# A change to a kernel

A Trainium2 kernel in Tile for eight cores. Each change is traced through the code before it is run; then its result is given, and at the end why.

## The inputs

From the reference program:

~~~python
D_MODEL = 1024
BATCH = 1
SEQ = 256
DEPTH = 2
CTX_LEN = 256
GRID_W = 64
D_MIX = D_MODEL
RET_DIM = D_MIX // 2
DIFF_DIM = D_MIX - RET_DIM
RET_HEADS = 4
RET_HEAD_DIM = RET_DIM // RET_HEADS
DIFF_HEADS = 4
DIFF_V_HEAD = DIFF_DIM // DIFF_HEADS
DIFF_QK_HEAD = DIFF_V_HEAD // 2
D_PROJ = 4 * RET_DIM + 3 * DIFF_DIM
PROJ_SPLITS = [RET_DIM, 2 * RET_DIM, 3 * RET_DIM, 4 * RET_DIM, 4 * RET_DIM + DIFF_DIM, 4 * RET_DIM + 2 * DIFF_DIM]
CHUNK = 128
Q_BLOCK = 128
D_FF = 2816
N_EXPERTS = 8
TOP_K = 2
N_DENSE = (DEPTH + 1) // 2
N_MOE = DEPTH // 2
ROPE_BASE = 10000.0
EPS = 1e-6
kernel_name = "hymba_retnet_diffattn_moe_prefix_block"
~~~

The reference program's inputs, by name, type and shape, before any split over the cores:

~~~text
x: bfloat16 [1, 256, 1024]
c: bfloat16 [1, 1024]
ctx: bfloat16 [1, 256, 1024]
c_ctx: bfloat16 [1024]
ada_w: bfloat16 [2, 1024, 6144]
ada_b: bfloat16 [2, 6144]
norm1_g: bfloat16 [2, 1024]
norm2_g: bfloat16 [2, 1024]
w_in: bfloat16 [2, 1024, 3584]
ret_decay_fwd: bfloat16 [2, 4]
ret_decay_bwd: bfloat16 [2, 4]
ret_gn_g: bfloat16 [2, 512]
diff_qn_g: bfloat16 [2, 64]
diff_kn_g: bfloat16 [2, 64]
lam_q1: bfloat16 [2, 64]
lam_k1: bfloat16 [2, 64]
lam_q2: bfloat16 [2, 64]
lam_k2: bfloat16 [2, 64]
diff_subln_g: bfloat16 [2, 128]
w_out: bfloat16 [2, 1024, 1024]
ffn_w_gate: bfloat16 [1, 1024, 2816]
ffn_w_up: bfloat16 [1, 1024, 2816]
ffn_w_down: bfloat16 [1, 2816, 1024]
router_w: bfloat16 [1, 1024, 8]
router_b: bfloat16 [1, 8]
moe_w_gate: bfloat16 [1, 8, 1024, 2816]
moe_w_up: bfloat16 [1, 8, 1024, 2816]
moe_w_down: bfloat16 [1, 8, 2816, 1024]
~~~

## The kernel

This version passes the check below. Parts that the changes do not touch are left out, as marked.

~~~python
import math
import ml_dtypes
import numpy as np
import concourse.bass as bass
import concourse.tile as tile
from concourse import mybir
BF = mybir.dt.bfloat16
F16 = mybir.dt.float16
F32 = mybir.dt.float32
I32 = mybir.dt.int32
AF = mybir.ActivationFunctionType
OP = mybir.AluOpType
AX = mybir.AxisListType
GROUPS = [list(range(8))]
EPS = 1e-6
C0 = 128
FB = ((0, 128), (128, 128), (256, 96))
NFE = 22
def input_shard_spec():
    c8 = ("core_a", "core_b", "hbm")
    c4 = ("core_a", "core_b")
    return {
# ... lines 23 to 39 left out
    def rope(t):
        ang = np.concatenate([(t // 64)[:, None] * inv, (t % 64)[:, None] * inv], 1)
        ang = np.concatenate([ang] * 4, 1).T
        return np.cos(ang), np.sin(ang)
# ... lines 44 to 65 left out
def kernel(tc: tile.TileContext, ins: dict, outs: list) -> None:
    nc = tc.nc
    ve, sc, gp, te, sy = nc.vector, nc.scalar, nc.gpsimd, nc.tensor, nc.sync
# ... lines 69 to 73 left out
    pid = nc.partition_id([mybir.EngineType.SP, mybir.EngineType.DVE, mybir.EngineType.PE])
# ... lines 75 to 77 left out
    with ExitStack() as st:
        cst = st.enter_context(tc.sbuf_pool(name="cst", bufs=1))
# ... lines 80 to 82 left out
        big = st.enter_context(tc.sbuf_pool(name="big", bufs=1))
        class Region:
            def __init__(self, lo, hi):
                self.lo, self.hi, self.at = lo, hi, lo
            def tile(self, shape, dt, name):
                n = math.prod(shape[1:]) * mybir.dt.size(dt)
                n = -(-n // 32) * 32
                assert self.at + n <= self.hi, (name, self.at, n, self.hi)
                t = big.tile(list(shape), dt, name=name, offset=self.at)
                self.at += n
                return t
        RB = 45056
        r_wg, r_wu, r_wd = (lambda: Region(0, RB)), (lambda: Region(RB, 2 * RB)), (lambda: Region(2 * RB, 3 * RB))
        S_LO, S_MID, S_HI = 3 * RB, 3 * RB + 27648, 3 * RB + 27648 + 14336
        reg_g, reg_u, reg_d = r_wg(), r_wu(), r_wd()
        s_hi0 = Region(S_MID, S_HI)
        def psum(name, dt=F32):
            return ps.tile([128, 2048 // mybir.dt.size(dt)], dt, name=name, tag="ps")
        def bc(ap, shape):
            return ap.to_broadcast(shape)
        epsc = cst.tile([128, 1], F32, name="epsc")
        ve.memset(epsc[:], EPS)
        LNEXP, SILU = "natural_log_exp_and_others", "silu_and_others"
        loaded, users = [None], []
        NOSYNC = mybir.DependencyInfo(mybir.DependencyClass.NoSync, mybir.DependencyReason.DATA)
        def table(name):
            t = sc.preload_act_table_set(name)
            for u in users:
                tc.add_manual_dep(t.ins, u, NOSYNC, reason="table")
            users.clear()
            loaded[0] = t.ins.name
        def actv(*a, **k):
            i = sc.activation(*a, **k)
            tc.add_manual_dep(i.ins, loaded[0], NOSYNC, reason="table")
            users.append(i.ins.name)
            return i
        table(LNEXP)
        def rsqrt(out, in_, scale=1.0):
            actv(out, in_, AF.Ln, bias=epsc[: out.shape[0]], scale=scale)
            actv(out, out, AF.Exp, scale=-0.5)
        def silu_exp(out, x, t):
            ve.tensor_scalar(t, x, -80.0, None, OP.max)
            actv(t, t, AF.Exp, scale=-1.0)
            actv(t, t, AF.Ln, bias=1.0)
            actv(t, t, AF.Exp, scale=-1.0)
            ve.tensor_tensor(out, t, x, OP.mult)
        SYNC = mybir.DependencyInfo(mybir.DependencyClass.Sync, mybir.DependencyReason.DATA)
        loads = {}
        def after(anchor, *starts):
            loads.setdefault(anchor, []).extend(starts)
        def reached(anchor, inst):
            for s in loads.pop(anchor, []):
                tc.add_manual_dep(s().ins, inst.ins.name, SYNC, reason=anchor)
        identb = cst.tile([128, 128], BF, name="identb")
        sy.dma_start(out=identb[:], in_=d_bf[:, :])
        rowa = cst.tile([28, 128], BF, name="rowa")
        rowb = cst.tile([40, 128], BF, name="rowb")
        sy.dma_start(out=rowa[12:20, :], in_=ins["c"][0, :].rearrange("(k p) -> k p", p=128))
        sy.dma_start(out=rowa[20:28, :], in_=ins["c_ctx"][:].rearrange("(k p) -> k p", p=128))
        sy.dma_start(out=rowa[0:12, :], in_=ins["ada_b"][:, :].rearrange("l (i p) -> (l i) p", p=128))
        ada0 = reg_u.tile([128, 8, 768], BF, "ada0")
        xn = reg_u.tile([128, 8, 512], F32, "xn")
        u_mark = reg_u.at
        xrow = reg_u.tile([128, 4, 1024], BF, "xrow")
        for xc, n in ((0, "x"), (1, "ctx")):
            sy.dma_start(out=xrow[:, 2 * xc : 2 * xc + 2, :], in_=ins[n][0].rearrange("(b p) d -> p b d", p=128))
        adaw = [ada0, reg_g.tile([128, 8, 768], BF, "ada1")]
        def load_ada(l, k):
            return sy.dma_start(
                out=adaw[l][:, k : k + 2, :],
                in_=ins["ada_w"][l, 128 * k : 128 * k + 256, :].rearrange("(k p) f -> p k f", p=128),
            )
        for k in range(0, 8, 2):
            load_ada(0, k)
        pcc = cst.tile([128, 272], F32, name="pcc")
# ... lines 158 to 160 left out
        dec = cst.tile([128, 4], BF, name="dec")
        for i, n in ((0, "ret_decay_fwd"), (2, "ret_decay_bwd")):
            sy.dma_start(out=dec[:, i : i + 2], in_=ins[n][:, :].rearrange("l o -> (l o)").partition_broadcast(128))
        f32c = cst.tile([128, 896], F32, name="f32c")
        sy.dma_start(out=f32c[:], in_=d_f32[:, 0:896])
        f32n = s_hi0.tile([128, 512], F32, "f32n")
# ... lines 167 to 172 left out
        f16c = cst.tile([128, 512], F16, name="f16c")
        sy.dma_start(out=f16c[:], in_=d_f16[:, :])
        ident, blk64, tri, ones16 = (f16c[:, 128 * i : 128 * i + 128] for i in range(4))
        rtmp = Region(S_LO, S_MID)
        lamv = rtmp.tile([128, 4, 2, 64], BF, "lamv")
# ... lines 178 to 183 left out
        rbt = cst.tile([128, 8], BF, name="rbt")
        rwt = cst.tile([128, 8, 8], BF, name="rwt")
        win, wout = [], []
        for l in range(2):
            reg = (reg_g, reg_d)[l]
            win.append(reg.tile([128, 8, 7, 128], BF, f"win{l}"))
            wout.append(reg.tile([128, 8, 1024], BF, f"wout{l}"))
        def load_win(l, k):
            v = ins["w_in"][l].rearrange("(k p) (g h c) -> h k p g c", p=128, g=7, h=4)
            return sy.dma_start(out=win[l][:, k], in_=v[bass.ds(head, 1), k].rearrange("o p g c -> (o p) g c"))
        def load_wout(l, k):
            return sy.dma_start(
                out=wout[l][:, k : k + 2],
                in_=ins["w_out"][l, 128 * k : 128 * k + 256, :].rearrange("(k p) f -> p k f", p=128),
            )
        d_mark = reg_d.at
        wfg = reg_d.tile([128, 8, 352], BF, "wfg")
        wfu = reg_d.tile([128, 8, 352], BF, "wfu")
        wfd = s_hi0.tile([128, 3, 1024], BF, "wfd")
        def load_ffn(dst, n, k):
            return sy.dma_start(out=dst[:, k : k + 4], in_=ins[n][0, 128 * k : 128 * k + 512, :].rearrange("(k p) f -> p k f", p=128))
        def load_wfd(i):
            f0, fn = FB[i]
            return sy.dma_start(out=wfd[:fn, i, :], in_=ins["ffn_w_down"][0, f0 : f0 + fn, :])
        def load_router():
            sy.dma_start(out=rbt[:], in_=ins["router_b"][0, :].partition_broadcast(128))
            return sy.dma_start(out=rwt[:], in_=ins["router_w"][0].rearrange("(k p) e -> p k e", p=128))
        ru, rg_, rd = r_wu(), r_wg(), r_wd()
        NP = NFE // 2
        wu, wg, wd = [None] * NP, [None] * NP, [None] * NP
        def load_gu(dst, reg, n, f):
            dst[f] = reg.tile([128, 8, 256], BF, f"{n}{f}")
            return sy.dma_start(out=dst[f][:], in_=ins[n][0, 0, :, 256 * f : 256 * f + 256].rearrange("(k p) f -> p k f", p=128))
        def load_wd(f):
            wd[f] = rd.tile([128, 2, 1024], BF, f"wd{f}")
            return sy.dma_start(out=wd[f][:], in_=ins["moe_w_down"][0, 0, 256 * f : 256 * f + 256, :].rearrange("(f p) d -> p f d", p=128))
# ... lines 220 to 234 left out
        cola = cst.tile([128, 28], F32, name="cola")
        ve.tensor_copy(cola[:], tpa[:, 0:28])
        th = cst.tile([128, 16], F32, name="th")
        sil = cst.tile([128, 16], F32, name="sil")
        silu_exp(sil[:], cola[:, 12:28], th[:])
        silc = cst.tile([128, 8, 2], F16, name="silc")
        ve.tensor_copy(silc[:].rearrange("p k v -> p v k"), sil[:].rearrange("p (v k) -> p v k", v=2))
        modt = [None, None]
        def gather(src, shape, dt, name, reg=None):
            sh = [shape[0], 8] + list(shape[1:])
            dst = reg.tile(sh, dt, name) if reg else act.tile(sh, dt, name=name)
            with tc.collective(replica_groups=GROUPS, shared_outs=[dst[:]], sems=1) as cc:
                cc.remote_dma_broadcast_einops(dst[:], src[:], remote_sem=cc.sems[0], repeat="R p f -> S p R f")
                cc.wait_inc(cc.sems[0], 16, acquire=[dst[:]])
            return dst
        def gather_h(src, nx, name, reg):
            dst = reg.tile([128, 8 * nx, 8, 32], F16, name)
            sv = src.rearrange("p (a j) -> p a j", j=32)
            m = 4 * nx
            with tc.collective(replica_groups=GROUPS, shared_outs=[dst[:]], sems=2) as cc:
                for i in range(2):
                    cc.remote_dma_broadcast_einops(
                        dst[:, m * i : m * i + m], sv[:, m * i : m * i + m], remote_sem=cc.sems[i], repeat="R p a j -> S p a R j"
                    )
                for i in range(2):
                    cc.wait_inc(cc.sems[i], 16, acquire=[dst[:, m * i : m * i + m]])
            return dst[:].rearrange("p (k x) S j -> p k (x S j)", k=8)
        def alltoall(src, F, name, reg=None):
            dst = reg.tile([128, 8, F], F16, name) if reg else act.tile([128, 8, F], F16, name=name)
            with tc.collective(replica_groups=GROUPS, shared_outs=[dst[:]], sems=1) as cc:
                cc.remote_dma_broadcast_einops(dst[:], src[:], remote_sem=cc.sems[0], rearrange="R p S f -> S p R f")
                cc.wait_inc(cc.sems[0], 16, acquire=[dst[:]])
            return dst
        def ada(l):
            mp = psum(f"mp{l}")
            for k in range(8):
                for i in range(6):
                    te.matmul(mp[:, 2 * i : 2 * i + 2], adaw[l][:, k, 128 * i : 128 * i + 128], silc[:, k, :], start=(k == i == 0), stop=(k == 7 and i == 5))
            mine = cst.tile([128, 12], F32, name=f"modmine{l}")
            ve.tensor_tensor(
                mine[:].rearrange("p (i v) -> p i v", v=2),
                mp[:, 0:12].rearrange("p (i v) -> p i v", v=2),
                bc(cola[:, 6 * l : 6 * l + 6].unsqueeze(2), [128, 6, 2]),
                OP.add,
            )
            full = gather(mine, [128, 12], F32, f"mod{l}")
            modt[l] = full[:].rearrange("p r (i v) -> p (r i) v", v=2)
        def mod(l, j):
            return modt[l][:, 8 * j : 8 * j + 8, :]
        ab = {}
        def make_ab(l):
            for n, (g, js, jc) in enumerate(((g1[l], 0, 1), (g2[l], 3, 4))):
                a = cst.tile([128, 8, 2], F32, name=f"A{l}{n}")
                i = ve.scalar_tensor_tensor(a[:], mod(l, jc), 1.0, bc(g.unsqueeze(2), [128, 8, 2]), OP.add, OP.mult)
                if n == 0:
                    reached(f"mod{l}", i)
                ab[l, n] = (a, mod(l, js))
        xsq = rtmp.tile([128, 4], F32, "xsq")
        for b in range(4):
            junk = rtmp.tile([128, 1024], BF, f"junkx{b % 2}") if b < 2 else junks[b % 2]
            junks = [junk] if b == 0 else (junks + [junk] if b == 1 else junks)
            if b % 2 == 0:
                actv(junk[:], xrow[:, b], AF.Square, accum_out=xsq[:, b : b + 1])
            else:
                ve.scalar_tensor_tensor(junk[:], xrow[:, b], 1.0, xrow[:, b], OP.mult, OP.mult, accum_out=xsq[:, b : b + 1])
        xps = [psum(f"xps{i}", BF) for i in range(4)]
        for k in range(8):
            for b in range(4):
                te.transpose(
                    xps[k // 2][:, 512 * (k % 2) + 128 * b : 512 * (k % 2) + 128 * b + 128],
                    xrow[:, b, 128 * k : 128 * k + 128],
                    identb[:],
                )
        onesb = cst.tile([128, 128], BF, name="onesb")
        ve.memset(onesb[:], 1.0 / 1024)
        one1 = cst.tile([128, 128], BF, name="one1")
        gp.memset(one1[:], 1.0)
        xr_ = rtmp.tile([128, 4], F32, "xr_")
        rsqrt(xr_[:], xsq[:], 1.0 / 1024)
        xrh = rtmp.tile([128, 4], BF, "xrh")
        ve.tensor_copy(xrh[:], xr_[:])
        xrl = rtmp.tile([128, 2, 4], F32, "xrl")
        ve.tensor_copy(xrl[:, 0], xrh[:])
        ve.tensor_tensor(xrl[:, 1], xr_[:], xrl[:, 0], OP.subtract)
        rxp = psum("rxp")
        dg = rtmp.tile([128, 8, 128], BF, "dg")
        for b in range(4):
            for c in range(2):
                ve.tensor_scalar(dg[:, 2 * b + c], identb[:], xrl[:, c, b : b + 1], None, OP.mult)
            for c in range(2):
                te.matmul(rxp[:, 128 * b : 128 * b + 128], one1[:], dg[:, 2 * b + c], start=(c == 0), stop=(c == 1))
        ada(0)
        rstx = rtmp.tile([128, 512], F32, "rstx")
        sc.copy(rstx[:], rxp[:])
        xres = act.tile([128, 8, 2, 32], F32, name="xres")
        for q in range(4):
            v = xps[q][:].rearrange("p (k f) -> p k f", k=2)
            ve.tensor_tensor(xn[:, 2 * q : 2 * q + 2], v, bc(rstx[:].unsqueeze(1), [128, 2, 512]), OP.mult)
        for q in range(4):
            ve.tensor_copy(
                xres[:, 2 * q : 2 * q + 2].rearrange("p k x (s i) -> p (k x s) i", s=2),
                xps[q][:].rearrange("p (a f) -> p a f", f=128)[:, :, bass.ds(pid * 16, 16)],
            )
        tpb = psum("tpb", BF)
        te.transpose(tpb[:, 0:40], rowb[:], identb[:40, :40])
        cols = cst.tile([128, 40], F32, name="cols")
        ve.tensor_copy(cols[:], tpb[:, 0:40])
        g1 = [cols[:, 8 * l : 8 * l + 8] for l in range(2)]
        g2 = [cols[:, 16 + 8 * l : 24 + 8 * l] for l in range(2)]
        make_ab(0)
        reg_u.at = u_mark
        h0 = reg_u.tile([128, 8, 512], F16, "h0")
        h0lo = reg_u.tile([128, 8, 512], F16, "h0lo")
        A, B = ab[0, 0]
        h32 = [rtmp.tile([128, 512], F32, f"h32{i}") for i in range(3)]
        for k in range(8):
            t = h32[k % 3]
            for x in range(2):
                xs = slice(256 * x, 256 * x + 256)
                actv(h0[:, k, xs], xn[:, k, xs], AF.Identity, scale=A[:, k, x : x + 1], bias=B[:, k, x : x + 1])
            for x in range(2):
                xs = slice(256 * x, 256 * x + 256)
                ve.tensor_scalar(t[:, xs], xn[:, k, xs], A[:, k, x : x + 1], B[:, k, x : x + 1], OP.mult, OP.add)
            (gp if k % 2 else ve).tensor_tensor(h0lo[:, k], t[:], h0[:, k], OP.subtract)
        lnt = cst.tile([128, 4], F32, name="lnt")
        lg = cst.tile([128, 4], F32, name="lg")
        absd = cst.tile([128, 4], F32, name="absd")
        actv(absd[:], dec[:], AF.Abs)
        actv(lnt[:], absd[:], AF.Exp, scale=-1.0)
        actv(lnt[:], lnt[:], AF.Ln, bias=1.0)
        mn = cst.tile([128, 4], F32, name="mn")
        ve.tensor_scalar(mn[:], dec[:], 0.0, None, OP.min)
        ve.tensor_tensor(lg[:], mn[:], lnt[:], OP.subtract)
        lnks = -0.5 * math.log(128.0)
        lgb = cst.tile([128, 4], F32, name="lgb")
        ve.tensor_scalar(lgb[:], lg[:], 256.0, lnks, OP.mult, OP.add)
        nlg = cst.tile([128, 4], F32, name="nlg")
        ve.tensor_scalar(nlg[:], lg[:], -1.0, None, OP.mult)
        kscol = cst.tile([128, 1], F32, name="kscol")
        ve.memset(kscol[:], lnks)
        dtab = [cst.tile([128, 4, 128], F32, name=f"D{l}") for l in range(2)]
        def make_dtab(l, reg):
            D = dtab[l]
            dl = reg.tile([128, 2, 128], F32, f"dl{l}")
            ad = reg.tile([128, 2, 128], F32, f"ad{l}")
            for b in range(2):
                gp.tensor_scalar(dl[:, b], jrow[:, 0:128], tk[l][:, b : b + 1], None, OP.subtract)
            actv(ad[:], dl[:], AF.Abs)
            ef = reg.tile([128, 2, 128], F32, f"ef{l}")
            eb = reg.tile([128, 2, 128], F32, f"eb{l}")
            actv(ef[:], ad[:], AF.Exp, scale=lg[:, l : l + 1], bias=kscol[:])
            actv(eb[:], ad[:], AF.Exp, scale=lg[:, 2 + l : 3 + l], bias=kscol[:])
            ve.scalar_tensor_tensor(ef[:], dl[:], 0.0, ef[:], OP.is_ge, OP.mult)
            ve.scalar_tensor_tensor(eb[:], dl[:], 0.0, eb[:], OP.is_le, OP.mult)
            gp.tensor_tensor(D[:, 0:2], ef[:], eb[:], OP.add)
            cf = reg.tile([128, 2, 128], F32, f"cf{l}")
            cb = reg.tile([128, 2, 128], F32, f"cb{l}")
            actv(cf[:], dl[:], AF.Exp, scale=lg[:, l : l + 1], bias=lgb[:, l : l + 1])
            actv(cb[:], dl[:], AF.Exp, scale=nlg[:, 2 + l : 3 + l], bias=lgb[:, 2 + l : 3 + l])
            gp.tensor_tensor(D[:, 2:4], cf[:], cb[:], OP.add)
        lp = rtmp.tile([128, 4, 64], F32, "lp")
        gp.tensor_tensor(lp[:, 0:2], lamv[:, 0], lamv[:, 1], OP.mult)
        gp.tensor_tensor(lp[:, 2:4], lamv[:, 2], lamv[:, 3], OP.mult)
        ls = cst.tile([128, 4], F32, name="ls")
        ve.tensor_reduce(ls[:], lp[:], AX.X, OP.add)
        actv(ls[:], ls[:], AF.Exp)
        nlam, lam_i = [], []
        for l in range(2):
            li = 0.8 - 0.6 * float(np.exp(-0.3 * l))
            t = cst.tile([128, 1], F32, name=f"nlam{l}")
            ve.scalar_tensor_tensor(t[:], ls[:, 2 + l : 3 + l], -li, ls[:, l : l + 1], OP.add, OP.subtract)
            nlam.append(t)
            lam_i.append(li)
        sclc = cst.tile([128, 8], F32, name="sclc")
        gp.tensor_copy(sclc[:, 0:2], cols[:, 32:34])
        for l in range(2):
            gp.tensor_scalar(sclc[:, 2 + l : 3 + l], cols[:, 34 + l : 35 + l], 1.0 - lam_i[l], None, OP.mult)
        gp.tensor_scalar(sclc[:, 4:6], cols[:, 36:38], 0.125, None, OP.mult)
        gp.tensor_copy(sclc[:, 6:8], cols[:, 38:40])
        ropes = []
        for l in range(2):
            gq, gk = sclc[:, 4 + l : 5 + l], sclc[:, 6 + l : 7 + l]
            rtq = cst.tile([128, 128], F32, name=f"rtq{l}")
            rtk = cst.tile([128, 128], F32, name=f"rtk{l}")
            cqg = cst.tile([128, 128], F32, name=f"cqg{l}")
            ckg = cst.tile([128, 256], F32, name=f"ckg{l}")
            gp.tensor_scalar(rtq[:], rt, gq, None, OP.mult)
            gp.tensor_scalar(rtk[:], rt, gk, None, OP.mult)
            gp.tensor_scalar(cqg[:], cosq, gq, None, OP.mult)
            gp.tensor_scalar(ckg[:], rope_k[l][0], gk, None, OP.mult)
            ropes.append((gq, gk, rtq, rtk, cqg, ckg))
        make_dtab(0, rtmp)
        def mixer(l, hk, hlok, hkb, hq, hloq):
            nx = 2 if l == 0 else 1
            nq = 128 * nx
            W = win[l]
            reg = Region(S_LO, S_MID)
            sink = rope_k[l][1]
            def mw(shape, dt, name):
                return reg.tile(shape, dt, name + str(l))
            gq, gk, rtq, rtk, cqg, ckg = ropes[l]
            dkp, dqp, rkp, rqp = psum("dkp"), psum("dqp"), psum("rkp"), psum("rqp")
            first = None
            for k in range(8):
                i = te.matmul(dkp[:], W[:, k, 5], hk(k), start=(k == 0), stop=False)
                first = first or i
                te.matmul(dqp[:, :nq], W[:, k, 4], hq(k), start=(k == 0), stop=False)
            reached(f"h{l}", first)
            for k in range(8):
                te.matmul(dkp[:], W[:, k, 5], hlok(k), start=False, stop=(k == 7))
                te.matmul(dqp[:, :nq], W[:, k, 4], hloq(k), start=False, stop=(k == 7))
            for k in range(8):
                te.matmul(rkp[:], W[:, k, 1], hk(k), start=(k == 0), stop=(k == 7))
                te.matmul(rqp[:, :nq], W[:, k, 0], hq(k), start=(k == 0), stop=(k == 7))
            sqk = mw([128, 512], F16, "sqk")
            sqq = mw([128, 256], F16, "sqq")
            kraw = mw([128, 256], F32, "kraw")
            qraw = mw([128, 128], F32, "qraw")
            actv(sqk[:], dkp[:], AF.Square)
            ve.tensor_copy(kraw[:], dkp[:, 0:256])
            actv(sqq[:, :nq], dqp[:, :nq], AF.Square)
            ve.tensor_copy(qraw[:], dqp[:, 0:128])
            msk, msq, rot = psum("msk"), psum("msq"), psum("rot")
            te.matmul(rot[:, 0:256], rtk[:], kraw[:], start=True, stop=True)
            te.matmul(msk[:], blk64, sqk[:], start=True, stop=True)
            te.matmul(rot[:, 256:384], rtq[:], qraw[:], start=True, stop=True)
            te.matmul(msq[:, :nq], blk64, sqq[:, :nq], start=True, stop=True)
            rsk = mw([128, 512], F32, "rsk")
            rsq = mw([128, 256], F32, "rsq")
            rsqrt(rsk[:], msk[:])
            rsqrt(rsq[:, :nq], msq[:, :nq])
            kf = mw([128, 512], F32, "kf")
            qf = mw([128, 256], F32, "qf")
            t1k = mw([128, 256], F32, "t1k")
            t1q = mw([128, 128], F32, "t1q")
            gp.tensor_tensor(t1k[:], kraw[:], ckg[:], OP.mult)
            gp.tensor_tensor(t1q[:], qraw[:], cqg[:], OP.mult)
            ve.tensor_tensor(kf[:, 0:256], rot[:, 0:256], sink, OP.mult)
            ve.tensor_tensor(qf[:, 0:128], rot[:, 256:384], sinq, OP.mult)
            ve.tensor_tensor(kf[:, 0:256], kf[:, 0:256], t1k[:], OP.add)
            ve.tensor_tensor(qf[:, 0:128], qf[:, 0:128], t1q[:], OP.add)
            ve.scalar_tensor_tensor(kf[:, 256:512], dkp[:, 256:512], gk, rsk[:, 256:512], OP.mult, OP.mult)
            ve.tensor_tensor(kf[:, 0:256], kf[:, 0:256], rsk[:, 0:256], OP.mult)
            ve.tensor_tensor(qf[:, 0:128], qf[:, 0:128], rsq[:, 0:128], OP.mult)
            if nx == 2:
                ve.scalar_tensor_tensor(qf[:, 128:256], dqp[:, 128:256], gq, rsq[:, 128:256], OP.mult, OP.mult)
            khi = mw([128, 512], F16, "khi")
            klo = mw([128, 512], F16, "klo")
            qhi = mw([128, 256], F16, "qhi")
            qlo = mw([128, 256], F16, "qlo")
            sc.copy(khi[:], kf[:])
            sc.copy(qhi[:, :nq], qf[:, :nq])
            ve.tensor_tensor(klo[:], kf[:], khi[:], OP.subtract)
            ve.tensor_tensor(qlo[:, :nq], qf[:, :nq], qhi[:, :nq], OP.subtract)
            v16 = mw([128, 4, 256], F16, "v16")
            for b in range(4):
                vp = psum("vp")
                for k in range(8):
                    te.matmul(vp[:, 0:256], hkb(k, b), W[:, k, 2:7:4, :], start=(k == 0), stop=(k == 7))
                sc.copy(v16[:, b], vp[:, 0:256])
            rk16 = mw([128, 512], F16, "rk16")
            rq16 = mw([128, 256], F16, "rq16")
            ve.tensor_copy(rk16[:], rkp[:])
            ve.tensor_copy(rq16[:, :nq], rqp[:, :nq])
            gps = psum("gps")
            for k in range(8):
                te.matmul(gps[:, :nq], W[:, k, 3], hq(k), start=(k == 0), stop=(k == 7))
            gth = mw([128, 256], F32, "gth")
            sg = mw([128, 256], F32, "sg")
            silu_exp(sg[:, :nq], gps[:, :nq], gth[:, :nq])
            send = act.tile([128, 8, 32 * nx], F16, name=f"mixs{l}")
            sv = send[:].rearrange("p S (t x i) -> p S t x i", t=2, i=16)
            regs = [reg, Region(S_LO, S_LO + 7168)]
            def diff(x):
                k0 = 0 if x == 0 else 2
                nb = 4 - k0
                nk = 128 * nb
                q0 = 128 * x
                def mw(shape, dt, name):
                    return regs[x].tile(shape, dt, name + str(l))
                p16 = mw([128, 2, 512], F16, f"p16{x}")
                sums = mw([128, 2], F32, f"sums{x}")
                nmx = mw([128, 2], F32, f"nmx{x}")
                for c in range(2):
                    pp = slice(64 * c, 64 * c + 64)
                    sp = psum("sp")
                    kk = slice(128 * k0, 512)
                    te.matmul(sp[:, :nk], qhi[pp, q0 : q0 + 128], khi[pp, kk], start=True, stop=False)
                    te.matmul(sp[:, :nk], qlo[pp, q0 : q0 + 128], khi[pp, kk], start=False, stop=False)
                    te.matmul(sp[:, :nk], qhi[pp, q0 : q0 + 128], klo[pp, kk], start=False, stop=True)
                    ve.reduce_max(nmx[:, c : c + 1], sp[:, :nk], AX.X, negate=True)
                    actv(p16[:, c, :nk], sp[:, :nk], AF.Exp, bias=nmx[:, c : c + 1], accum_out=sums[:, c : c + 1])
                rc = mw([128, 2], F32, f"rc{x}")
                ve.reciprocal(rc[:], sums[:])
                cf_ = mw([128, 1], F32, f"cf_{x}")
                ve.tensor_scalar(cf_[:], sums[:, 0:1], rc[:, 1:2], nlam[l][:], OP.mult, OP.mult)
                a16 = mw([128, 512], F16, f"a16{x}")
                ve.scalar_tensor_tensor(a16[:, :nk], p16[:, 1, :nk], cf_[:], p16[:, 0, :nk], OP.mult, OP.add)
                at = psum("at", F16)
                for b in range(nb):
                    te.transpose(at[:, 128 * b : 128 * b + 128], a16[:, 128 * b : 128 * b + 128], ident)
                atb = mw([128, 512], F16, f"atb{x}")
                ve.tensor_copy(atb[:, :nk], at[:, :nk])
                do = psum("do")
                for b in range(nb):
                    te.matmul(do[:, 0:128], atb[:, 128 * b : 128 * b + 128], v16[:, k0 + b, 128:256], start=(b == 0), stop=(b == nb - 1))
                junk = mw([128, 128], F16, f"junk{x}")
                ssq = mw([128, 1], F32, f"ssq{x}")
                actv(junk[:], do[:, 0:128], AF.Square, scale=rc[:, 0:1], accum_out=ssq[:])
                r2 = mw([128, 1], F32, f"r2{x}")
                rsqrt(r2[:], ssq[:], 1.0 / 128)
                yd = mw([128, 128], F16, f"yd{x}")
                ve.tensor_scalar(yd[:], do[:, 0:128], r2[:], rc[:, 0:1], OP.mult, OP.mult)
                yt2 = psum("yt2", F16)
                te.transpose(yt2[:, 0:128], yd[:], ident)
                actv(sv[:, :, 1, x, :], yt2[:, 0:128].rearrange("p (S i) -> p S i", i=16), AF.Identity, scale=sclc[:, 2 + l : 3 + l])
            def ret(x):
                k0 = 0 if x == 0 else 2
                nb = 4 - k0
                nk = 128 * nb
                q0 = 128 * x
                def mw(shape, dt, name):
                    return regs[x].tile(shape, dt, name + str(l))
                rs = psum("rs")
                for b in range(nb):
                    te.matmul(rs[:, 128 * b : 128 * b + 128], rk16[:, 128 * (k0 + b) : 128 * (k0 + b) + 128], rq16[:, q0 : q0 + 128], start=True, stop=True)
                sd = mw([128, 4, 128], F16, f"sd{x}")
                ve.tensor_tensor(sd[:, :nb], rs[:, :nk].rearrange("p (b q) -> p b q", q=128), dtab[l][:, 0:nb], OP.mult)
                ro = psum("ro")
                for b in range(nb):
                    te.matmul(ro[:, 0:128], sd[:, b], v16[:, k0 + b, 0:128], start=(b == 0), stop=(b == nb - 1))
                st6 = mw([128, 6], F32, f"st6{x}")
                mv = mw([128, 2], F32, f"mv{x}")
                ve.bn_stats(st6[:], ro[:, 0:128])
                ve.bn_aggr(mv[:], st6[:])
                rstd = mw([128, 1], F32, f"rstd{x}")
                rsqrt(rstd[:], mv[:, 1:2])
                y16 = mw([128, 128], F16, f"y16{x}")
                ve.tensor_scalar(y16[:], ro[:, 0:128], mv[:, 0:1], rstd[:], OP.subtract, OP.mult)
                yt = psum("yt", F16)
                te.transpose(yt[:, 0:128], y16[:], ident)
                ve.scalar_tensor_tensor(
                    sv[:, :, 0, x, :],
                    yt[:, 0:128].rearrange("p (S i) -> p S i", i=16),
                    sclc[:, l : l + 1],
                    sg[:, q0 : q0 + 128].rearrange("p (S i) -> p S i", i=16),
                    OP.mult,
                    OP.mult,
                )
            for x in range(nx):
                diff(x)
            for x in range(nx):
                ret(x)
            recv = alltoall(send, 32 * nx, f"mixr{l}")
            op = psum("op")
            nt = 32 * nx
            for d in range(8):
                for c in range(8):
                    t, h = divmod(c, 4)
                    i = te.matmul(
                        op[:, nt * d : nt * d + nt],
                        wout[l][:, c, 128 * d : 128 * d + 128],
                        recv[:, 2 * h : 2 * h + 2, 16 * nx * t : 16 * nx * (t + 1)],
                        start=(c == 0),
                        stop=(c == 7),
                    )
                    if d == c == 0:
                        reached(f"mix{l}", i)
            o5 = op[:, 0 : 8 * nt].rearrange("p (d s x i) -> p d s x i", d=8, s=2, x=nx)
            for x in range(nx):
                tmp = wk.tile([128, 8, 2, 16], F32, name="tmpo")
# ... lines 606 to 609 left out
        def norm_own(l, n, nx, name, lo=False):
            A, B = ab[l, n]
            T = 32 * nx
            sq = wk.tile([128, 8, 64], BF, name="sqo")
# ... lines 614 to 618 left out
            h = wk.tile([128, 8, 2, 32], F32, name="hown")
            hv = h[:, :, 0:nx, :]
            ve.tensor_tensor(hv, xr, bc(A[:, :, 0:nx].unsqueeze(3), [128, 8, nx, 32]), OP.mult)
            r = wk.tile([128, 64], F32, name="rown")
# ... lines 623 to 625 left out
            o = wk.tile([128, 512], F16, name="own16")[:, : 8 * T]
# ... lines 627 to 633 left out
            o2 = wk.tile([128, 512], F16, name="own16lo")[:, : 8 * T]
            ve.tensor_tensor(o2.rearrange("p (k x i) -> p k x i", k=8, x=nx), hv, ov, OP.subtract)
            return o, o2
        def xq(src):
            return lambda k: src[:, k].rearrange("p (x t) -> p x t", x=2)[:, :, bass.ds(half * 128, 128)]
# ... lines 639 to 643 left out
        a16 = reg.tile([128, 3, 512], F16, "affn")
        slf0 = None
        for f, (f0, fn) in enumerate(FB):
# ... lines 647 to 652 left out
            sl = reg.tile([128, 512], F16, f"slf{f}") if f < 2 else slf0
# ... lines 654 to 656 left out
        ys = reg.tile([128, 8, 512], F16, "ysend")
# ... lines 658 to 675 left out
        tmp = wk.tile([128, 16, 32], F32, name="tmpf")
# ... lines 677 to 681 left out
        reg_d.at = d_mark
        h1a = gather_h(h1, 2, "h1all", reg_d)
        h1l = gather_h(h1lo, 2, "h1loall", s_hi1)
        def sq_(src):
            v = src.rearrange("p k (a b) -> p k a b", b=32)
            return lambda k: v[:, k, 0:8, bass.ds(half * 16, 16)]
# ... lines 688 to 692 left out
        lt = act.tile([128, 2, 8], F32, name="lt")
# ... lines 694 to 698 left out
        mx8 = act.tile([128, 2, 8], F32, name="mx8")
# ... lines 700 to 702 left out
        le8 = act.tile([128, 2, 8], F32, name="le8")
        le = act.tile([128, 2], F32, name="le")
        ve.tensor_tensor(le8[:], lt[:], bc(onehot.unsqueeze(1), [128, 2, 8]), OP.mult)
        ve.tensor_reduce(le[:], le8[:], AX.X, OP.add)
        sel = act.tile([128, 2], F32, name="sel")
        ve.tensor_tensor(sel[:], le[:], v2, OP.is_ge)
        sel16 = act.tile([128, 2], F16, name="sel16")
        ve.tensor_copy(sel16[:], sel[:])
        ed = act.tile([128, 4], F32, name="ed")
# ... lines 712 to 714 left out
        den = act.tile([128, 2], F32, name="den")
        ve.tensor_scalar(den[:], ed[:, 2:4], 1.0, None, OP.add)
        ve.reciprocal(den[:], den[:])
        gate = act.tile([128, 2], F32, name="gate")
# ... lines 719 to 726 left out
        pos = act.tile([128, 3], F32, name="pos")
        ve.tensor_copy(pos[:], pop[:, 0:3])
        cnt = act.tile([128, 1], I32, name="cnt")
        ve.tensor_copy(cnt[:], pos[:, 2:3])
        table(SILU)
        htok = reg.tile([128, 2, 1024], F16, "htok")
# ... lines 733 to 740 left out
        zs = reg.tile([128, 8, 256], F16, "zsend")
        def expert_tiles(n, tag):
            return [
                reg.tile(shape, dt, nm + tag)
# ... lines 745 to 754 left out
            ]
        def expert(s0, n, first, tiles):
            P, Pg, pgt, hs, ae, y16, sla, slb = tiles
            for b in range(2):
# ... lines 759 to 783 left out
            for d in range(8):
# ... lines 785 to 792 left out
                else:
                    sc.copy(dst, src)
        tiles = expert_tiles(C0, "m")
        expert(0, C0, True, tiles)
        engines = [mybir.EngineType.PE, mybir.EngineType.Activation, mybir.EngineType.DVE, mybir.EngineType.Pool, mybir.EngineType.SP]
        nrows = nc.values_load(cnt[0:1, 0:1], engines=engines, min_val=0, max_val=256)
        with tc.If(nrows > C0):
            expert(C0, C0, False, tiles)
        zr = alltoall(zs, 256, "zrecv", Region(S_MID, S_HI))
        sp = psum("zsum")
        for r in range(8):
            te.matmul(sp[:, 0:256], ident, zr[:, r], start=(r == 0), stop=(r == 7))
        reg = r_wg()
        x4 = reg.tile([128, 8, 32], F32, "x4")
        ve.tensor_tensor(x4[:], sp[:, 0:256].rearrange("p (k i) -> p k i", i=32), bc(mod(1, 5)[:, :, 0:1], [128, 8, 32]), OP.mult)
        ve.tensor_tensor(x4[:], x4[:], xres[:, :, 0, :], OP.add)
        identf = cst.tile([128, 128], F32, name="identf")
        ve.tensor_copy(identf[:], ident)
        orow = reg.tile([32, 1024], BF, "orow")
        for c in range(2):
            tp = psum("tpo")
            for k in range(4):
                te.transpose(tp[:32, 128 * k : 128 * k + 128], x4[:, 4 * c + k, :], identf[:])
            (ve.tensor_copy if c else sc.copy)(orow[:, 512 * c : 512 * c + 512], tp[:32, :])
        oall = gather(orow, [32, 1024], BF, "oall", reg)
        ov = outs[0][0].rearrange("(s S i) d -> s i S d", s=2, S=8)
        for s in range(2):
            sy.dma_start(out=ov[s], in_=oall[16 * s : 16 * s + 16])
~~~

## The check

Each version is built for the chip and then run in the instruction-level simulator with its race detector on. The run must end, and the outputs must be finite and agree with the reference within bounds. A version can fail by a data race, a semaphore race, a deadlock, NaN or inf, wrong values, a read of memory that it has not written, or a refusal by the build. The simulator fills memory that was never written with NaN and refuses most reads of bytes that still belong to an earlier tile. Tile gives a tile its slot at its first write; tiles of one tag take their slots in the order in which the code first writes them, while other ready work may be reordered; a deadlock over slots is found when the kernel is built.

## Change 1, to the kernel above

~~~diff
--- before.py
+++ after.py
@@ -121,8 +121,8 @@
             actv(out, in_, AF.Ln, bias=epsc[: out.shape[0]], scale=scale)
             actv(out, out, AF.Exp, scale=-0.5)
         def silu_exp(out, x, t):
-            ve.tensor_scalar(t, x, -80.0, None, OP.max)
-            actv(t, t, AF.Exp, scale=-1.0)
+            actv(t, x, AF.Exp, scale=-1.0)
+            gp.tensor_scalar(t, t, 1e30, None, OP.min)
             actv(t, t, AF.Ln, bias=1.0)
             actv(t, t, AF.Exp, scale=-1.0)
             ve.tensor_tensor(out, t, x, OP.mult)
@@ -135,6 +135,10 @@
                 tc.add_manual_dep(s().ins, inst.ins.name, SYNC, reason=anchor)
         identb = cst.tile([128, 128], BF, name="identb")
         sy.dma_start(out=identb[:], in_=d_bf[:, :])
+        sel12 = cst.tile([128, 24], BF, name="sel12")
+        for l in range(2):
+            for v in range(2):
+                gp.tensor_copy(sel12[:, 12 * l + v : 12 * l + 12 : 2], identb[:, 6 * l : 6 * l + 6])
         rowa = cst.tile([28, 128], BF, name="rowa")
         rowb = cst.tile([40, 128], BF, name="rowb")
         sy.dma_start(out=rowa[12:20, :], in_=ins["c"][0, :].rearrange("(k p) -> k p", p=128))
@@ -269,14 +273,10 @@
             mp = psum(f"mp{l}")
             for k in range(8):
                 for i in range(6):
-                    te.matmul(mp[:, 2 * i : 2 * i + 2], adaw[l][:, k, 128 * i : 128 * i + 128], silc[:, k, :], start=(k == i == 0), stop=(k == 7 and i == 5))
+                    te.matmul(mp[:, 2 * i : 2 * i + 2], adaw[l][:, k, 128 * i : 128 * i + 128], silc[:, k, :], start=(k == i == 0), stop=False)
             mine = cst.tile([128, 12], F32, name=f"modmine{l}")
-            ve.tensor_tensor(
-                mine[:].rearrange("p (i v) -> p i v", v=2),
-                mp[:, 0:12].rearrange("p (i v) -> p i v", v=2),
-                bc(cola[:, 6 * l : 6 * l + 6].unsqueeze(2), [128, 6, 2]),
-                OP.add,
-            )
+            te.matmul(mp[:, 0:12], rowa[:12, :], sel12[:12, 12 * l : 12 * l + 12], start=False, stop=True)
+            sc.copy(mine[:], mp[:, 0:12])
             full = gather(mine, [128, 12], F32, f"mod{l}")
             modt[l] = full[:].rearrange("p r (i v) -> p (r i) v", v=2)
         def mod(l, j):
@@ -288,6 +288,7 @@
                 i = ve.scalar_tensor_tensor(a[:], mod(l, jc), 1.0, bc(g.unsqueeze(2), [128, 8, 2]), OP.add, OP.mult)
                 if n == 0:
                     reached(f"mod{l}", i)
+                    ab[l, "inst"] = i
                 ab[l, n] = (a, mod(l, js))
         xsq = rtmp.tile([128, 4], F32, "xsq")
         for b in range(4):
@@ -307,22 +308,17 @@
                 )
         onesb = cst.tile([128, 128], BF, name="onesb")
         ve.memset(onesb[:], 1.0 / 1024)
-        one1 = cst.tile([128, 128], BF, name="one1")
-        gp.memset(one1[:], 1.0)
         xr_ = rtmp.tile([128, 4], F32, "xr_")
         rsqrt(xr_[:], xsq[:], 1.0 / 1024)
-        xrh = rtmp.tile([128, 4], BF, "xrh")
-        ve.tensor_copy(xrh[:], xr_[:])
-        xrl = rtmp.tile([128, 2, 4], F32, "xrl")
-        ve.tensor_copy(xrl[:, 0], xrh[:])
-        ve.tensor_tensor(xrl[:, 1], xr_[:], xrl[:, 0], OP.subtract)
+        identf = cst.tile([128, 128], F32, name="identf")
+        gp.tensor_copy(identf[:], identb[:])
+        one1 = rtmp.tile([128, 128], F32, "one1")
+        gp.memset(one1[:], 1.0)
         rxp = psum("rxp")
-        dg = rtmp.tile([128, 8, 128], BF, "dg")
+        dg = rtmp.tile([128, 4, 128], F32, "dg")
         for b in range(4):
-            for c in range(2):
-                ve.tensor_scalar(dg[:, 2 * b + c], identb[:], xrl[:, c, b : b + 1], None, OP.mult)
-            for c in range(2):
-                te.matmul(rxp[:, 128 * b : 128 * b + 128], one1[:], dg[:, 2 * b + c], start=(c == 0), stop=(c == 1))
+            ve.tensor_scalar(dg[:, b], identf[:], xr_[:, b : b + 1], None, OP.mult)
+            te.matmul(rxp[:, 128 * b : 128 * b + 128], one1[:], dg[:, b], start=True, stop=True)
         ada(0)
         rstx = rtmp.tile([128, 512], F32, "rstx")
         sc.copy(rstx[:], rxp[:])
@@ -330,11 +326,6 @@
         for q in range(4):
             v = xps[q][:].rearrange("p (k f) -> p k f", k=2)
             ve.tensor_tensor(xn[:, 2 * q : 2 * q + 2], v, bc(rstx[:].unsqueeze(1), [128, 2, 512]), OP.mult)
-        for q in range(4):
-            ve.tensor_copy(
-                xres[:, 2 * q : 2 * q + 2].rearrange("p k x (s i) -> p (k x s) i", s=2),
-                xps[q][:].rearrange("p (a f) -> p a f", f=128)[:, :, bass.ds(pid * 16, 16)],
-            )
         tpb = psum("tpb", BF)
         te.transpose(tpb[:, 0:40], rowb[:], identb[:40, :40])
         cols = cst.tile([128, 40], F32, name="cols")
@@ -342,6 +333,9 @@
         g1 = [cols[:, 8 * l : 8 * l + 8] for l in range(2)]
         g2 = [cols[:, 16 + 8 * l : 24 + 8 * l] for l in range(2)]
         make_ab(0)
+        behind = ab[0, "inst"].ins.name
+        def late(inst):
+            tc.add_manual_dep(inst.ins, behind, NOSYNC, reason="late")
         reg_u.at = u_mark
         h0 = reg_u.tile([128, 8, 512], F16, "h0")
         h0lo = reg_u.tile([128, 8, 512], F16, "h0lo")
@@ -356,14 +350,19 @@
                 xs = slice(256 * x, 256 * x + 256)
                 ve.tensor_scalar(t[:, xs], xn[:, k, xs], A[:, k, x : x + 1], B[:, k, x : x + 1], OP.mult, OP.add)
             (gp if k % 2 else ve).tensor_tensor(h0lo[:, k], t[:], h0[:, k], OP.subtract)
+        for q in range(4):
+            late(ve.tensor_copy(
+                xres[:, 2 * q : 2 * q + 2].rearrange("p k x (s i) -> p (k x s) i", s=2),
+                xps[q][:].rearrange("p (a f) -> p a f", f=128)[:, :, bass.ds(pid * 16, 16)],
+            ))
         lnt = cst.tile([128, 4], F32, name="lnt")
         lg = cst.tile([128, 4], F32, name="lg")
         absd = cst.tile([128, 4], F32, name="absd")
-        actv(absd[:], dec[:], AF.Abs)
+        late(actv(absd[:], dec[:], AF.Abs))
         actv(lnt[:], absd[:], AF.Exp, scale=-1.0)
         actv(lnt[:], lnt[:], AF.Ln, bias=1.0)
         mn = cst.tile([128, 4], F32, name="mn")
-        ve.tensor_scalar(mn[:], dec[:], 0.0, None, OP.min)
+        late(ve.tensor_scalar(mn[:], dec[:], 0.0, None, OP.min))
         ve.tensor_tensor(lg[:], mn[:], lnt[:], OP.subtract)
         lnks = -0.5 * math.log(128.0)
         lgb = cst.tile([128, 4], F32, name="lgb")
@@ -379,7 +378,7 @@
             ad = reg.tile([128, 2, 128], F32, f"ad{l}")
             for b in range(2):
                 gp.tensor_scalar(dl[:, b], jrow[:, 0:128], tk[l][:, b : b + 1], None, OP.subtract)
-            actv(ad[:], dl[:], AF.Abs)
+            late(actv(ad[:], dl[:], AF.Abs))
             ef = reg.tile([128, 2, 128], F32, f"ef{l}")
             eb = reg.tile([128, 2, 128], F32, f"eb{l}")
             actv(ef[:], ad[:], AF.Exp, scale=lg[:, l : l + 1], bias=kscol[:])
@@ -396,7 +395,7 @@
         gp.tensor_tensor(lp[:, 0:2], lamv[:, 0], lamv[:, 1], OP.mult)
         gp.tensor_tensor(lp[:, 2:4], lamv[:, 2], lamv[:, 3], OP.mult)
         ls = cst.tile([128, 4], F32, name="ls")
-        ve.tensor_reduce(ls[:], lp[:], AX.X, OP.add)
+        late(ve.tensor_reduce(ls[:], lp[:], AX.X, OP.add))
         actv(ls[:], ls[:], AF.Exp)
         nlam, lam_i = [], []
         for l in range(2):
@@ -433,23 +432,35 @@
             def mw(shape, dt, name):
                 return reg.tile(shape, dt, name + str(l))
             gq, gk, rtq, rtk, cqg, ckg = ropes[l]
-            dkp, dqp, rkp, rqp = psum("dkp"), psum("dqp"), psum("rkp"), psum("rqp")
-            first = None
-            for k in range(8):
-                i = te.matmul(dkp[:], W[:, k, 5], hk(k), start=(k == 0), stop=False)
-                first = first or i
-                te.matmul(dqp[:, :nq], W[:, k, 4], hq(k), start=(k == 0), stop=False)
-            reached(f"h{l}", first)
-            for k in range(8):
-                te.matmul(dkp[:], W[:, k, 5], hlok(k), start=False, stop=(k == 7))
-                te.matmul(dqp[:, :nq], W[:, k, 4], hloq(k), start=False, stop=(k == 7))
-            for k in range(8):
-                te.matmul(rkp[:], W[:, k, 1], hk(k), start=(k == 0), stop=(k == 7))
-                te.matmul(rqp[:, :nq], W[:, k, 0], hq(k), start=(k == 0), stop=(k == 7))
             sqk = mw([128, 512], F16, "sqk")
             sqq = mw([128, 256], F16, "sqq")
             kraw = mw([128, 256], F32, "kraw")
             qraw = mw([128, 128], F32, "qraw")
+            rsk = mw([128, 512], F32, "rsk")
+            rsq = mw([128, 256], F32, "rsq")
+            kf = mw([128, 512], F32, "kf")
+            dkp, dqp, rkp, rqp = psum("dkp"), psum("dqp"), psum("rkp"), psum("rqp")
+            for k in range(8):
+                te.matmul(dkp[:], W[:, k, 5], hk(k), start=(k == 0), stop=False)
+                te.matmul(dqp[:, :nq], W[:, k, 4], hq(k), start=(k == 0), stop=False)
+            for k in range(8):
+                te.matmul(rkp[:], W[:, k, 1], hk(k), start=(k == 0), stop=(k == 7))
+                te.matmul(rqp[:, :nq], W[:, k, 0], hq(k), start=(k == 0), stop=(k == 7))
+            rk16 = mw([128, 512], F16, "rk16")
+            rq16 = mw([128, 256], F16, "rq16")
+            sc.copy(rk16[:], rkp[:])
+            sc.copy(rq16[:, :nq], rqp[:, :nq])
+            gps = psum("gps")
+            for k in range(8):
+                te.matmul(gps[:, :nq], W[:, k, 3], hq(k), start=(k == 0), stop=(k == 7))
+            gth = mw([128, 256], F32, "gth")
+            sg = mw([128, 256], F32, "sg")
+            silu_exp(sg[:, :nq], gps[:, :nq], gth[:, :nq])
+            for k in range(8):
+                i = te.matmul(dkp[:], W[:, k, 5], hlok(k), start=False, stop=(k == 7))
+                if k == 0:
+                    reached(f"h{l}", i)
+                te.matmul(dqp[:, :nq], W[:, k, 4], hloq(k), start=False, stop=(k == 7))
             actv(sqk[:], dkp[:], AF.Square)
             ve.tensor_copy(kraw[:], dkp[:, 0:256])
             actv(sqq[:, :nq], dqp[:, :nq], AF.Square)
@@ -459,11 +470,8 @@
             te.matmul(msk[:], blk64, sqk[:], start=True, stop=True)
             te.matmul(rot[:, 256:384], rtq[:], qraw[:], start=True, stop=True)
             te.matmul(msq[:, :nq], blk64, sqq[:, :nq], start=True, stop=True)
-            rsk = mw([128, 512], F32, "rsk")
-            rsq = mw([128, 256], F32, "rsq")
             rsqrt(rsk[:], msk[:])
             rsqrt(rsq[:, :nq], msq[:, :nq])
-            kf = mw([128, 512], F32, "kf")
             qf = mw([128, 256], F32, "qf")
             t1k = mw([128, 256], F32, "t1k")
             t1q = mw([128, 128], F32, "t1q")
@@ -492,16 +500,6 @@
                 for k in range(8):
                     te.matmul(vp[:, 0:256], hkb(k, b), W[:, k, 2:7:4, :], start=(k == 0), stop=(k == 7))
                 sc.copy(v16[:, b], vp[:, 0:256])
-            rk16 = mw([128, 512], F16, "rk16")
-            rq16 = mw([128, 256], F16, "rq16")
-            ve.tensor_copy(rk16[:], rkp[:])
-            ve.tensor_copy(rq16[:, :nq], rqp[:, :nq])
-            gps = psum("gps")
-            for k in range(8):
-                te.matmul(gps[:, :nq], W[:, k, 3], hq(k), start=(k == 0), stop=(k == 7))
-            gth = mw([128, 256], F32, "gth")
-            sg = mw([128, 256], F32, "sg")
-            silu_exp(sg[:, :nq], gps[:, :nq], gth[:, :nq])
             send = act.tile([128, 8, 32 * nx], F16, name=f"mixs{l}")
             sv = send[:].rearrange("p S (t x i) -> p S t x i", t=2, i=16)
             regs = [reg, Region(S_LO, S_LO + 7168)]
@@ -524,20 +522,24 @@
                     te.matmul(sp[:, :nk], qhi[pp, q0 : q0 + 128], klo[pp, kk], start=False, stop=True)
                     ve.reduce_max(nmx[:, c : c + 1], sp[:, :nk], AX.X, negate=True)
                     actv(p16[:, c, :nk], sp[:, :nk], AF.Exp, bias=nmx[:, c : c + 1], accum_out=sums[:, c : c + 1])
+                yield
                 rc = mw([128, 2], F32, f"rc{x}")
                 ve.reciprocal(rc[:], sums[:])
                 cf_ = mw([128, 1], F32, f"cf_{x}")
                 ve.tensor_scalar(cf_[:], sums[:, 0:1], rc[:, 1:2], nlam[l][:], OP.mult, OP.mult)
                 a16 = mw([128, 512], F16, f"a16{x}")
                 ve.scalar_tensor_tensor(a16[:, :nk], p16[:, 1, :nk], cf_[:], p16[:, 0, :nk], OP.mult, OP.add)
+                yield
                 at = psum("at", F16)
                 for b in range(nb):
                     te.transpose(at[:, 128 * b : 128 * b + 128], a16[:, 128 * b : 128 * b + 128], ident)
                 atb = mw([128, 512], F16, f"atb{x}")
                 ve.tensor_copy(atb[:, :nk], at[:, :nk])
+                yield
                 do = psum("do")
                 for b in range(nb):
                     te.matmul(do[:, 0:128], atb[:, 128 * b : 128 * b + 128], v16[:, k0 + b, 128:256], start=(b == 0), stop=(b == nb - 1))
+                yield
                 junk = mw([128, 128], F16, f"junk{x}")
                 ssq = mw([128, 1], F32, f"ssq{x}")
                 actv(junk[:], do[:, 0:128], AF.Square, scale=rc[:, 0:1], accum_out=ssq[:])
@@ -545,6 +547,7 @@
                 rsqrt(r2[:], ssq[:], 1.0 / 128)
                 yd = mw([128, 128], F16, f"yd{x}")
                 ve.tensor_scalar(yd[:], do[:, 0:128], r2[:], rc[:, 0:1], OP.mult, OP.mult)
+                yield
                 yt2 = psum("yt2", F16)
                 te.transpose(yt2[:, 0:128], yd[:], ident)
                 actv(sv[:, :, 1, x, :], yt2[:, 0:128].rearrange("p (S i) -> p S i", i=16), AF.Identity, scale=sclc[:, 2 + l : 3 + l])
@@ -558,11 +561,14 @@
                 rs = psum("rs")
                 for b in range(nb):
                     te.matmul(rs[:, 128 * b : 128 * b + 128], rk16[:, 128 * (k0 + b) : 128 * (k0 + b) + 128], rq16[:, q0 : q0 + 128], start=True, stop=True)
+                yield
                 sd = mw([128, 4, 128], F16, f"sd{x}")
                 ve.tensor_tensor(sd[:, :nb], rs[:, :nk].rearrange("p (b q) -> p b q", q=128), dtab[l][:, 0:nb], OP.mult)
+                yield
                 ro = psum("ro")
                 for b in range(nb):
                     te.matmul(ro[:, 0:128], sd[:, b], v16[:, k0 + b, 0:128], start=(b == 0), stop=(b == nb - 1))
+                yield
                 st6 = mw([128, 6], F32, f"st6{x}")
                 mv = mw([128, 2], F32, f"mv{x}")
                 ve.bn_stats(st6[:], ro[:, 0:128])
@@ -571,6 +577,7 @@
                 rsqrt(rstd[:], mv[:, 1:2])
                 y16 = mw([128, 128], F16, f"y16{x}")
                 ve.tensor_scalar(y16[:], ro[:, 0:128], mv[:, 0:1], rstd[:], OP.subtract, OP.mult)
+                yield
                 yt = psum("yt", F16)
                 te.transpose(yt[:, 0:128], y16[:], ident)
                 ve.scalar_tensor_tensor(
@@ -581,10 +588,9 @@
                     OP.mult,
                     OP.mult,
                 )
-            for x in range(nx):
-                diff(x)
-            for x in range(nx):
-                ret(x)
+            live = [f(x) for x in range(nx) for f in (diff, ret)]
+            while live:
+                live = [g for g in live if next(g, 0) is None]
             recv = alltoall(send, 32 * nx, f"mixr{l}")
             op = psum("op")
             nt = 32 * nx
@@ -806,8 +812,6 @@
         x4 = reg.tile([128, 8, 32], F32, "x4")
         ve.tensor_tensor(x4[:], sp[:, 0:256].rearrange("p (k i) -> p k i", i=32), bc(mod(1, 5)[:, :, 0:1], [128, 8, 32]), OP.mult)
         ve.tensor_tensor(x4[:], x4[:], xres[:, :, 0, :], OP.add)
-        identf = cst.tile([128, 128], F32, name="identf")
-        ve.tensor_copy(identf[:], ident)
         orow = reg.tile([32, 1024], BF, "orow")
         for c in range(2):
             tp = psum("tpo")
~~~

### Trace

1. The hunks in order.
 - `silu_exp`: the DVE clamp becomes a Pool `min` after the first Exp.
 - `sel12` is a new [128,24] BF tile filled by four Pool copies.
 - `ada`: the bias is now a 12-row matmul into `mp`, evacuated by `sc.copy`.
 - `make_ab` stores an instruction under `ab[l, "inst"]`.
 - `rxp`: `one1` and `dg` become F32, the hi/lo split goes, and `identf` moves up.
 - The `xres` copies move behind the `h0` loop, and `late` edges are added.
 - `mixer`: `rsk`, `rsq`, `kf` are allocated earlier, the `rk`/`gps` work moves between the two halves of `dkp`/`dqp`, and the `h{l}` anchor moves.
 - `diff` and `ret` become generators run in rotation.
 - The tail loses its `identf`.

2. `silu_exp`: `actv(t, x, AF.Exp, scale=-1.0)`, then `gp.tensor_scalar(t, t, 1e30, None, OP.min)`. Does Pool touch PSUM? The skill's PSUM page forbids that. In the printed calls `t` is `th` or `gth`, both SBUF F32; `x` may be PSUM (`gps`) but only ACT and DVE read it. ln(1+1e30) is about 69 and exp(-69) is finite. An inf needs x below about -88, far outside a normalised projection or a conditioning vector. The FFN lines 647 to 656 are left out, so any call there is not judged.

3. `sel12[:, 12*l+v : 12*l+12 : 2]`: l=0,v=0 gives columns 0,2,..,10; l=0,v=1 gives 1,..,11; l=1,v=1 gives 13,..,23. Each has six columns against `identb[:, 6l:6l+6]`. So entry (p, 12l+2i+v) is 1 exactly when p = 6l+i. All 24 columns are written before any read.

4. `te.matmul(mp[:, 0:12], rowa[:12, :], sel12[:12, 12*l : 12*l+12], start=False, stop=True)`: K=12, M=128, N=12, both BF at partition 0. The output (p, 2i+v) is `rowa[6l+i, p]`, which is what `cola[:, 6l+i]` held after the transpose. Does it add or overwrite? `start` holds only at k=i=0, which clears the bank; the k=0 matmuls for i=1..5 overwrite and set bits on columns 2..11; k=1..7 add. At the bias matmul all twelve columns have bits set, so it adds. Matmuls complete in program order on TensorE. `sc.copy(mine[:], mp[:, 0:12])` reads after it through a Tile dependency, and no other group shares that bank.

5. `rxp`: `dg[:, b] = identf * xr_[:, b]`, then F32 ones by F32 `dg`, N=128, one matmul per b with start and stop. Four starts clear the bank's bits, but nothing accumulates and data are kept. The column sum is `xr_[q, b]`, as before. `identf` is written by `gp.tensor_copy(identf[:], identb[:])` before its first reader, and the tail's transposes read the same identity in F32. F32 operands on TensorE already occur in `te.matmul(rot[:, 0:256], rtk[:], kraw[:], ...)`.

6. Space in `rtmp` (27648 bytes): lamv 1024, xsq 32, junk 4096, xr_ 32, one1 512, dg 2048, rstx 2048, h32 6144, lp 1024, six dtab tiles 6144. The total is 23104, leaving 4544; growth is 448. Lines 178 to 183 are left out and may use some. `cst` loses 256 bytes for `one1` and gains 64.

7. `late`: `tc.add_manual_dep(inst.ins, behind, NOSYNC, ...)`. As in `actv`, the first argument waits on the named one. Can this close a cycle? `behind` is the first `make_ab(0)` instruction; it needs `mod0`, hence `mp0`, `cola`, and `cols` from `tpb`. None of the late instructions (xres copies, Abs, min, reduce) feeds those. The edge carries no semaphore, but no data pass along it.

8. PSUM while `xps` lives longer: four `xps`, `rxp`, `mp0`, `tpb` make seven banks. The pool's `bufs` is in a left-out line; a [128,2048-byte] tile is one of eight banks, and the old mixer already needed `dkp, dqp, rkp, rqp, msk, msq, rot` and a `vp` in succession. `behind` thus needs no bank that `xps` must give up first, and the xres copies precede the mixer in code. `dkp` to `rqp` take the banks of `rxp`, `mp0`, `tpb` and a spare; `gps` then waits for an `xps` bank, freed by copies that depend on nothing in the mixer.

9. `xres` moved: its first read is the residual add at the end of `mixer(0, ...)`, behind all four copies. `xrow` may be overwritten by `h0`, but the copies read `xps`, so the transposes remain the last `xrow` readers.

10. `dkp` split: k=0..7 with `hk`, then `rkp`, `rqp`, `gps`, then `hlok` with `start=False` and stop at k=7. Does a start in between clear `dkp`'s bits? A start clears its own 2 KiB bank only, and each tile has a bank. Readers of `dkp` (`sqk`, `kraw`) follow the last matmul.

11. Anchor: `reached(f"h{l}", i)` now emits its loads at the first `hlok` matmul. Could something between need them? Between stand reads of `W`, `hk`, `hq` only, and all eight k of `W` were already read before the old call; `load_win` brings all seven groups together. Nothing there is first loaded by this anchor.

12. Mixer region: sqk 1024, sqq 512, kraw 1024, qraw 512, rsk 2048, rsq 1024, kf 2048 fill 0..8192. `regs[1]` covers 0..7168. With the hoisted allocation this prefix is as before, so the x=1 tiles (4800 in `diff`, 1376 in `ret`, 6176 in all) overlie tiles whose last reads (`klo`, the `rsk` multiplies) stand before the generators. Had `rk16` or `sg` come into the prefix, x=1 would overlie live data; they start at 8192. The x=0 tiles end near 25632 of 27648.

13. Rotation with nx=2, order diff0, ret0, diff1, ret1. Round 1: two `sp` come and go per diff, `rs0` and `rs1` stay. Round 2: `sd` frees both. Round 3: `at` comes and goes, `ro0`, `ro1` stay. Round 4: `do0`, `do1` stay, `ro` is freed. Round 5: `do` is freed, `yt` is read, ret ends. Round 6: `yt2`, diff ends. At most about four banks are live at a time, so no slot cycle. `next(g, 0) is None` keeps a yielding generator and drops an ended one after its last statement, so every part of `send` is written before `alltoall`. With nx=1 two generators run the same way.

14. Weighing: no fault is met in the printed lines. The riskiest new access is x=1's writes over the prefix while x=0 runs, closed by the hoisted `kf = mw([128, 512], F32, "kf")` that keeps the prefix at 8192 bytes. What remains is a possible unseen `silu_exp` call and possible unseen `rtmp` users. The forecast is that the version passes.

Verdict before the run: it passes the check (chance of passing: 83 in 100).

### Result

The version passed the check.

## Why change 1 passed

A near version deadlocked:

~~~text
concourse.bass_interp.DeadlockException: Deadlock detected!
Tile sd10_663 (needed by I-664, InstTensorTensor from kernel.py::566) is waiting for a slot of tag 'offset=138368 bytes=1024 bufs=1 align_bytes=32' of pool 'big' (bufs=1); live tiles on the bytes of that tag's free slots: sg0_504.
Tile a1610_661 (needed by I-662, InstTensorScalarPtr from kernel.py::531) is waiting for a slot of tag 'offset=137344 bytes=1024 bufs=1 align_bytes=32' of pool 'big' (bufs=1); live tiles on the bytes of that tag's free slots: sg0_504.
If tiles on the same bytes must be live at the same time, give one of them other bytes, for example with offset= or a larger ring window.
[cut]
~~~

From that version to this one:

~~~diff
--- before.py
+++ after.py
@@ -433,4 +433,11 @@
                 return reg.tile(shape, dt, name + str(l))
             gq, gk, rtq, rtk, cqg, ckg = ropes[l]
+            sqk = mw([128, 512], F16, "sqk")
+            sqq = mw([128, 256], F16, "sqq")
+            kraw = mw([128, 256], F32, "kraw")
+            qraw = mw([128, 128], F32, "qraw")
+            rsk = mw([128, 512], F32, "rsk")
+            rsq = mw([128, 256], F32, "rsq")
+            kf = mw([128, 512], F32, "kf")
             dkp, dqp, rkp, rqp = psum("dkp"), psum("dqp"), psum("rkp"), psum("rqp")
             for k in range(8):
@@ -455,8 +462,4 @@
                     reached(f"h{l}", i)
                 te.matmul(dqp[:, :nq], W[:, k, 4], hloq(k), start=False, stop=(k == 7))
-            sqk = mw([128, 512], F16, "sqk")
-            sqq = mw([128, 256], F16, "sqq")
-            kraw = mw([128, 256], F32, "kraw")
-            qraw = mw([128, 128], F32, "qraw")
             actv(sqk[:], dkp[:], AF.Square)
             ve.tensor_copy(kraw[:], dkp[:, 0:256])
@@ -468,9 +471,6 @@
             te.matmul(rot[:, 256:384], rtq[:], qraw[:], start=True, stop=True)
             te.matmul(msq[:, :nq], blk64, sqq[:, :nq], start=True, stop=True)
-            rsk = mw([128, 512], F32, "rsk")
-            rsq = mw([128, 256], F32, "rsq")
             rsqrt(rsk[:], msk[:])
             rsqrt(rsq[:, :nq], msq[:, :nq])
-            kf = mw([128, 512], F32, "kf")
             qf = mw([128, 256], F32, "qf")
             t1k = mw([128, 256], F32, "t1k")
~~~

The version holds because of byte placement. `regs = [reg, Region(S_LO, S_LO + 7168)]` puts the x=1 tiles over the start of the mixer's region, so that prefix must hold no tile whose last read itself needs an x=1 tile. The change moves `rk16`, `gth` and `sg` earlier in the code. The seven allocations from `sqk` to `kf`, hoisted above them, keep 8192 bytes ahead of `rk16`, while x=1 takes 6176.

In the near version those seven stood later. With S_LO = 135168, `rk16` took 135168 to 136192, `rq16` to 136704, `gth` to 137728 and `sg` to 138752. By allocation order `a161` lies at 137344 and `sd1` at 138368, each 1024 bytes: exactly the two offsets of the message, and both cut into `sg0_504`.

`sg` is released only after the last statement of `ret(1)`, which reads `sg[:, q0 : q0 + 128]`. That statement needs `yt`, hence `ro`, hence `sd1`, whose first write waits for `sg`: a cycle through one tile. `a161` waits on the same tile. The deciding rule, from the message, is that a tile gets its bytes only when the live tile on them is gone. The near version was refused while building, so nothing of it reaches a chip.

The trace in hindsight. The forecast was right, and step 12 decided it: 8192 bytes of prefix, 6176 of x=1 tiles, x=0 ending at 25632 all recount. Its sentence "Had `rk16` or `sg` come into the prefix, x=1 would overlie live data" points at the near version's fault, but loosely. Tile does not let x=1 overlie live data: it makes the x=1 tile wait. Of the two tiles only `sg` closes a cycle, since the last read of `rk16`, in the `rs` matmuls, reads no x=1 tile.

Step 6's 23104, 4544 and 448 and step 13's rounds also recount.

Resting on left-out lines: step 8 (the pool's `bufs`), step 9 (the first read of `xres`), and step 11, whose "Nothing there is first loaded by this anchor" depends on the unprinted `after` calls. Step 2's input range is a guess. The pass settles these doubts for the check's inputs, along with the possible unseen `silu_exp` call and `rtmp` users that step 14 left open.

To carry over. When allocations from a bump region are reordered and a second region reuses its first bytes, recompute the offsets and check that no tile under the reused bytes is read by a statement that itself needs the new tile.
